# A change to a kernel

A Trainium2 kernel in Tile. Each change is traced through the code before it is run; then its result is given, and at the end why.

## The inputs

From the reference program:

~~~python
D_MODEL = 2048
BATCH = 1
SEQ = 256
DEPTH = 1
SB_HEADS = 8
SB_HEAD_DIM = 128
SB_WIDTH = SB_HEADS * SB_HEAD_DIM
SB_BLOCK = 128
SSD_D_INNER = 2048
SSD_HEAD_DIM = 64
SSD_HEADS = SSD_D_INNER // SSD_HEAD_DIM
SSD_GROUPS = 8
SSD_HEADS_PER_GROUP = SSD_HEADS // SSD_GROUPS
SSD_STATE = 128
SSD_CONV = 4
SSD_CHUNK = 256
SSD_CONV_CH = SSD_D_INNER + 2 * SSD_GROUPS * SSD_STATE
MEM_LEN = 256
MEM_HEADS = 4
MEM_HEAD_DIM = 256
MEM_WIDTH = MEM_HEADS * MEM_HEAD_DIM
N_BRANCHES = 3
NORM_EPS = 1e-6
IN_SPLITS = (SB_WIDTH, SB_WIDTH, SB_WIDTH, SB_WIDTH,
             SSD_D_INNER, SSD_CONV_CH, SSD_HEADS,
             MEM_WIDTH, MEM_WIDTH,
             N_BRANCHES * D_MODEL)
IN_WIDTH = sum(IN_SPLITS)
kernel_name = 'hybrid_stickbreak_ssd_memory_gated'
_drawn_inputs = setup_inputs
def setup_inputs(seed: int = 0) -> dict:
    key = jax.random.key(seed)
    ks = jax.random.split(key, 20)
    def dense(k, fan_in, fan_out):
        return jax.random.normal(k, (DEPTH, fan_in, fan_out), jnp.float32) * fan_in ** -0.5
    def gain(k, dim):
        return 1.0 + 0.02 * jax.random.normal(k, (DEPTH, dim), jnp.float32)
    dt0 = jnp.exp(jax.random.uniform(ks[8], (DEPTH, SSD_HEADS), jnp.float32,
                                     float(np.log(1e-3)), float(np.log(1e-1))))
    dt_bias = dt0 + jnp.log(-jnp.expm1(-dt0))
    a_log = jnp.log(jax.random.uniform(ks[9], (DEPTH, SSD_HEADS), jnp.float32, 1.0, 16.0))
    return {
        'x': jax.random.normal(ks[0], (BATCH, SEQ, D_MODEL), jnp.float32),
        'mem': jax.random.normal(ks[1], (BATCH, MEM_LEN, D_MODEL), jnp.float32),
        'norm_w': gain(ks[2], D_MODEL),
        'mem_norm_w': gain(ks[3], D_MODEL),
        'w_in': dense(ks[4], D_MODEL, IN_WIDTH),
        'b_gate': 0.01 * jax.random.normal(ks[5], (DEPTH, N_BRANCHES * D_MODEL), jnp.float32),
        'conv_w': jax.random.normal(ks[6], (DEPTH, SSD_CONV, SSD_CONV_CH), jnp.float32) * SSD_CONV ** -0.5,
        'conv_b': 0.01 * jax.random.normal(ks[7], (DEPTH, SSD_CONV_CH), jnp.float32),
        'dt_bias': dt_bias,
        'a_log': a_log,
        'd_skip': 1.0 + 0.1 * jax.random.normal(ks[10], (DEPTH, SSD_HEADS), jnp.float32),
        'ssd_norm_w': gain(ks[11], SSD_D_INNER),
        'w_mem_kv': dense(ks[12], D_MODEL, 2 * MEM_WIDTH),
        'w_branch_sb': dense(ks[13], SB_WIDTH, D_MODEL),
        'w_branch_ssd': dense(ks[14], SSD_D_INNER, D_MODEL),
        'w_branch_mem': dense(ks[15], MEM_WIDTH, D_MODEL),
        'w_out': dense(ks[16], D_MODEL, D_MODEL),
        'final_norm_w': 1.0 + 0.02 * jax.random.normal(ks[17], (D_MODEL,), jnp.float32),
    }
def setup_inputs(seed=0):
    import zlib
    import numpy as np
    out = dict(_drawn_inputs(seed))
    spreads = {}
    factors = {'norm_w': 3.555,
     'mem_norm_w': 8.0,
     'b_gate': 26.698,
     'conv_b': 58.076,
     'ssd_norm_w': 48.512,
     'final_norm_w': 8.01,
     'd_skip': 8.0}
    for name, (base, spread) in spreads.items():
        noise = np.random.default_rng([zlib.crc32(name.encode()), seed]).standard_normal(out[name].shape)
        drawn = base * np.exp(spread * noise) if base else spread * noise
        out[name] = __import__('jax').numpy.asarray(drawn.astype(out[name].dtype))
    for name, factor in factors.items():
        out[name] = (out[name] * factor).astype(out[name].dtype)
    return out
~~~

## The kernel

This version passes the check below. Lines that stand in the diff are not repeated here, as marked.

~~~python
import math
from collections import deque
from contextlib import ExitStack
import concourse.bass as bass
import concourse.tile as tile
from concourse import mybir
from concourse.masks import make_identity
from concourse._compat import with_exitstack
F32 = mybir.dt.float32
F32R = mybir.dt.float32r
AF = mybir.ActivationFunctionType
ALU = mybir.AluOpType
AX = mybir.AxisListType
P = 128
D = 2048
T = 256
NKT = D // P
GW = 512
KC = 2
EPS = 1e-6
RAWB = 4
NEG = -1.0e30
SB_HEADS = 8
MEM_HEADS = 4
SSD_GROUPS = 8
SSD_HEADS = 32
C_SBQ, C_SBK, C_SBV, C_SBZ = 0, 1024, 2048, 3072
C_SSDZ, C_XBC, C_DT = 4096, 6144, 10240
C_MEMQ, C_MEMZ, C_GATE = 10272, 11296, 12320
@with_exitstack
def trunk_kernel(
    ctx: ExitStack,
    tc: tile.TileContext,
    x, mem, norm_w, mem_norm_w, w_in, b_gate, conv_w, conv_b, dt_bias, a_log,
    d_skip, ssd_norm_w, w_mem_kv, w_branch_sb, w_branch_ssd, w_branch_mem,
    w_out, final_norm_w, out,
):
    nc = tc.nc
    const = ctx.enter_context(tc.tile_pool(name="const", bufs=1))
    big = ctx.enter_context(tc.tile_pool(name="big", bufs=16))
    stage = ctx.enter_context(tc.tile_pool(name="stage", bufs=3))
    tmp = ctx.enter_context(tc.tile_pool(name="tmp", bufs=2))
    sm = ctx.enter_context(tc.tile_pool(name="sm", bufs=4))
    dram = ctx.enter_context(tc.tile_pool(name="dram", bufs=1, space=bass.MemoryType.DRAM))
    psA = ctx.enter_context(tc.tile_pool(name="psA", bufs=4, space=bass.MemoryType.PSUM))
    psB = ctx.enter_context(tc.tile_pool(name="psB", bufs=4, space=bass.MemoryType.PSUM))
    cnt = [0]
    def nm(s):
        cnt[0] += 1
        return f"{s}_{cnt[0]}"
    def slot(shape, dt=F32, n="slot"):
        return big.tile(shape, dt, tag="slot", name=nm(n))
    def t4(shape, n="t4"):
        return tmp.tile(shape, F32, tag="t4", name=nm(n), bufs=3)
    def ta(shape, n):
        return tmp.tile(shape, F32, tag="ta", name=nm(n), bufs=3)
    def tb(shape, n):
        return tmp.tile(shape, F32, tag="tb", name=nm(n), bufs=4)
    def tq(shape, n):
        return tmp.tile(shape, F32, tag="tq", name=nm(n), bufs=2)
    def small(shape, n="small"):
        return sm.tile(shape, F32, tag="small", name=nm(n), bufs=12)
# ... lines 63 to 73 stand in the diff
    ones = const.tile([P, P], F32, name="ones")
# ... lines 75 to 87 stand in the diff
    lower = const.tile([P, P], F32, name="lower")
    nc.gpsimd.affine_select(out=lower, in_=ones, compare_op=ALU.is_ge, fill=0.0,
                            base=0, pattern=[[1, P]], channel_multiplier=-1)
    smask = const.tile([P, 3, P], F32, name="smask")
    nc.gpsimd.memset(smask, 0.0)
    for i in (0, 2):
        nc.gpsimd.affine_select(out=smask[:, i], in_=smask[:, 1], compare_op=ALU.is_gt,
                                fill=NEG, base=0, pattern=[[1, P]], channel_multiplier=-1)
    dmask = const.tile([P, P], F32, name="dmask")
    nc.gpsimd.affine_select(out=dmask, in_=smask[:, 1], compare_op=ALU.is_ge,
                            fill=NEG, base=0, pattern=[[1, P]], channel_multiplier=-1)
    hrow = const.tile([P, 3, SSD_HEADS], F32, name="hrow")
    for i, v in enumerate((dt_bias, a_log, d_skip)):
        nc.scalar.dma_start(hrow[:, i], v.partition_broadcast(P))
# ... lines 102 to 108 stand in the diff
        m = small([P, k], "ms")
        nc.gpsimd.tensor_scalar(m, ss, 1.0 / n, EPS, ALU.mult, ALU.add)
        nc.gpsimd.tensor_tensor(dst, m, mhalf[:, 0:k], ALU.pow)
    def split(hi, lo, src, scale=None):
        h32 = hi.bitcast(F32)
        if scale is None:
            nc.scalar.activation(hi, src, AF.Copy)
            nc.vector.tensor_tensor(lo, src, h32, ALU.subtract)
        else:
            nc.scalar.activation(hi, src, AF.Copy, scale=scale)
            nc.vector.scalar_tensor_tensor(lo, src, scale, h32, ALU.mult, ALU.subtract)
    class Cols:
        def __init__(self, nk, n):
            self.hi = [slot([P, 8, T], F32R, n + "h") for _ in range(nk // 8)]
# ... lines 123 to 184 stand in the diff
                nc.scalar.activation(dst[:, t, c0:c0 + GW], acc[t], AF.Copy,
                                     scale=scales[:, t:t + 1])
# ... lines 187 to 196 stand in the diff
        for j in range(2):
            for t in range(2):
                nc.tensor.transpose(ps[:, j, t * P:(t + 1) * P],
                                    rows[t][:, (k0 + j) * P:(k0 + j + 1) * P], ident)
# ... lines 201 to 215 stand in the diff
    xrows, xload = load_rows(x, "xrows")
    ss_m = const.tile([P, 2, 4], F32, name="ss_m")
    ss_x = const.tile([P, 2, 4], F32, name="ss_x")
# ... lines 219 to 260 stand in the diff
        for t in range(2):
            for d in range(2):
                nc.tensor.matmul(lg[:, t], qM[:, 2 * h + d, t * P:(t + 1) * P],
                                 kT[:, 2 * h + d], start=(d == 0), stop=(d == 1))
        yield
        mx = small([P, 2], "mx")
        nc.vector.tensor_reduce(mx, lg, AX.X, ALU.max)
        nmx = small([P, 2], "nmx")
# ... lines 269 to 279 stand in the diff
            for t in range(2):
                nc.tensor.transpose(pp[:, m, t * P:(t + 1) * P], pr[:, t, m * P:(m + 1) * P],
                                    ident)
        pT = tb([P, 2, T], "mpT")
# ... lines 284 to 329 stand in the diff
        nc.vector.tensor_tensor(z, r, r, ALU.mult)
        nc.vector.tensor_scalar(po, z, 2.0 / 19.0, 2.0 / 17.0, ALU.mult, ALU.add)
# ... lines 332 to 355 stand in the diff
        nc.tensor.matmul(lg[:, 0:256], kS[:, h, 0:P], qS[:, h], start=True, stop=True)
# ... lines 357 to 367 stand in the diff
        cu = bank([P, 3 * P], "scu")
        nc.tensor.matmul(cu[:, 0:128], upper, sp[:, 0:128], start=True, stop=True)
        nc.tensor.matmul(cu[:, 128:256], upper, sp[:, 128:256], start=True, stop=False)
        nc.tensor.matmul(cu[:, 128:256], ones, sp[:, 256:384], start=False, stop=True)
# ... lines 372 to 396 stand in the diff
            for t in range(2):
                nc.scalar.activation(zD[t][:, c0:c0 + GW], acc[t], AF.Copy,
                                     scale=rs_x[:, t:t + 1])
        return evac
# ... lines 401 to 443 stand in the diff
        xp = bank([P, 2, T], "xp")
        for b in range(2):
            i = 2 * g + b
            for t in range(2):
                nc.tensor.transpose(xp[:, t, b * P:(b + 1) * P],
                                    cT[i // 8][:, i % 8, t * P:(t + 1) * P], ident)
        acb = []
        for j in range(2):
            a = ta([P, 2, T], "acb")
            nc.sync.dma_start(a, acT[4 * g + 2 * j:4 * g + 2 * j + 2].partition_broadcast(P))
            acb.append(a)
        yield
        xn = tb([P, 2, T], "xn")
        nc.scalar.activation(xn, xp, AF.Copy)
        xs = tb([P, 2, T], "xs")
        xn4 = xn.rearrange("p t (h c) -> p t h c", c=64)
        for t in range(2):
            nc.gpsimd.tensor_tensor(xs.rearrange("p t (h c) -> p t h c", c=64)[:, t], xn4[:, t],
                                    dts[:, t, heads].unsqueeze(2).to_broadcast([P, 4, 64]),
                                    ALU.mult)
            nc.gpsimd.tensor_tensor(xn4[:, t], xn4[:, t],
                                    drow[:, heads].unsqueeze(2).to_broadcast([P, 4, 64]),
                                    ALU.mult)
        cb = bank([P, 3 * P], "cb")
        bT, cTT = cT[2], cT[3]
        nc.tensor.matmul(cb[:, 0:256], bT[:, g, 0:P], cTT[:, g], start=True, stop=True)
        nc.tensor.matmul(cb[:, 256:384], bT[:, g, P:T], cTT[:, g, P:T], start=True, stop=True)
        yield
        y = bank([P, 2, T], "y")
        for j in range(2):
            d = t4([P, 2, 3 * P], "dec")
            a = acb[j]
            am = tq([P, 2, T], "am")
            a4 = a.rearrange("p h (q t) -> p (h q) t", t=P)
            nc.gpsimd.tensor_tensor(am.rearrange("p h (q t) -> p (h q) t", t=P), a4,
                                    dmask.unsqueeze(1).to_broadcast([P, 4, P]), ALU.add)
            for e in range(2):
                hd = 4 * g + 2 * j + e
                n0, n1 = nac[:, 0, hd:hd + 1], nac[:, 1, hd:hd + 1]
                nc.scalar.activation(d[:, e, 0:P], am[:, e, 0:P], AF.Exp, bias=n0)
                nc.scalar.activation(d[:, e, P:T], a[:, e, P:T], AF.Exp, bias=n0)
                nc.scalar.activation(d[:, e, T:T + P], am[:, e, P:T], AF.Exp, bias=n1)
            nc.vector.tensor_tensor(d, d, cb.unsqueeze(1).to_broadcast([P, 2, 3 * P]), ALU.mult)
            yield
            for e in range(2):
                xc = slice((2 * j + e) * 64, (2 * j + e + 1) * 64)
                nc.tensor.matmul(y[:, 0, xc], d[:, e, 0:P], xs[:, 0, xc], start=True, stop=True)
                nc.tensor.matmul(y[:, 1, xc], d[:, e, P:T], xs[:, 0, xc], start=True, stop=False)
                nc.tensor.matmul(y[:, 1, xc], d[:, e, T:T + P], xs[:, 1, xc], start=False,
                                 stop=True)
            yield
        nc.vector.tensor_tensor(xn, y, xn, ALU.add)
        ss = small([P, 2], "gss")
        for t in range(2):
            nc.gpsimd.tensor_tensor(xn[:, t], xn[:, t], zD[t][:, cs], ALU.mult)
            nc.scalar.activation(xs[:, t], xn[:, t], AF.Square, accum_out=ss[:, t:t + 1])
        rs = small([P, 2], "grs")
        rsqrt_mean(rs, ss, T, 2)
# ... lines 502 to 527 stand in the diff
    def branch_evac(br, g, sig):
        cs = slice(g * GW, (g + 1) * GW)
        def evac(acc):
            for t in range(2):
                if br == 0:
                    nc.vector.tensor_tensor(merged[t][:, cs], acc[t], sig[:, t], ALU.mult)
                else:
                    nc.vector.tensor_tensor(sig[:, t], acc[t], sig[:, t], ALU.mult)
# ... lines 536 to 551 stand in the diff
        if br == 2:
# ... lines 553 to 570 stand in the diff
    ssy = const.tile([P, 2, 4], F32, name="ssy")
    def out_half(t, g, acc, xr):
        cs = slice(g * GW, (g + 1) * GW)
        nc.vector.tensor_tensor(yo[t][:, cs], acc, xr, ALU.add)
        junk = tq([P, GW], "junk")
        nc.scalar.activation(junk, yo[t][:, cs], AF.Square, accum_out=ssy[:, t, g:g + 1])
        if g < 3:
            nc.gpsimd.tensor_tensor(yo[t][:, cs], yo[t][:, cs], fw[:, cs], ALU.mult)
    def x_chunk(g):
        xr = t4([P, 2, GW], "xr")
        nc.scalar.dma_start(
            xr, x[:, g * GW:(g + 1) * GW].rearrange("(t p) n -> p t n", p=P))
        return xr
    def out_evac(g):
        xr = x_chunk(g)
        def evac(acc):
            for t in range(2):
                out_half(t, g, acc[t], xr[:, t])
        return evac
    for g in range(3):
        gemm(mT[0], NKT, w_out, g * GW, out_evac(g))
    g = 3
    xr = x_chunk(g)
    his, los = [], []
    for k0 in range(0, NKT, KC):
        if k0 % 4 == 0:
            his.append(slot([P, 4, GW], F32R, "wlh"))
            los.append(slot([P, 4, GW], F32R, "wll"))
        raw = load_chunk(w_out, g * GW, GW, k0, KC)
        split(his[-1][:, k0 % 4:k0 % 4 + KC], los[-1][:, k0 % 4:k0 % 4 + KC], raw)
    for t in range(2):
        acc = psA.tile([P, GW], F32, tag="acc", name=nm("acc"))
        tt = slice(t * P, (t + 1) * P)
        for kt in range(NKT):
            lh, ll = mT[0].at(kt)
            wh, wl = his[kt // 4][:, kt % 4], los[kt // 4][:, kt % 4]
            nc.tensor.matmul(acc, lh[:, tt], wh, start=(kt == 0), stop=False)
            nc.tensor.matmul(acc, lh[:, tt], wl, start=False, stop=False)
            nc.tensor.matmul(acc, ll[:, tt], wh, start=False, stop=(kt == NKT - 1))
        out_half(t, g, acc, xr[:, t])
        s1 = small([P, 1], "fs")
        nc.vector.tensor_reduce(s1, ssy[:, t], AX.X, ALU.add)
        rs = small([P, 1], "frs")
        rsqrt_mean(rs, s1, D, 1)
        for q in (3, 0, 1, 2):
            cs = slice(q * GW, (q + 1) * GW)
            if q == 3:
                nc.vector.scalar_tensor_tensor(yo[t][:, cs], yo[t][:, cs], rs, fw[:, cs],
                                               ALU.mult, ALU.mult)
            elif q == 1:
                nc.vector.tensor_scalar(yo[t][:, cs], yo[t][:, cs], rs, None, ALU.mult)
            else:
                nc.scalar.activation(yo[t][:, cs], yo[t][:, cs], AF.Copy, scale=rs)
            eng = nc.sync if q % 2 else nc.scalar
            eng.dma_start(out[t * P:(t + 1) * P, cs], yo[t][:, cs])
_INS = ['x', 'mem', 'norm_w', 'mem_norm_w', 'w_in', 'b_gate', 'conv_w', 'conv_b', 'dt_bias',
        'a_log', 'd_skip', 'ssd_norm_w', 'w_mem_kv', 'w_branch_sb', 'w_branch_ssd',
        'w_branch_mem', 'w_out', 'final_norm_w']
_OUT = ((T, D), 'float32')
def kernel(**inputs):
    import numpy as _np
    import concourse.bacc as _bacc
    from concourse.bass_utils import run_bass_kernel_spmd as _run
    nc = _bacc.Bacc("TRN2", target_bir_lowering=False, num_devices=1)
    arrays, args = {}, []
    for name in _INS:
        a = _np.ascontiguousarray(inputs[name])
        if name != 'final_norm_w':
            a = a.reshape(a.shape[1:])
        arrays[f"in_{name}_dram"] = a
        args.append(nc.dram_tensor(f"in_{name}_dram", a.shape, mybir.dt.from_np(a.dtype),
                                   kind="ExternalInput").ap())
    o = nc.dram_tensor("out_0_dram", _OUT[0], F32, kind="ExternalOutput").ap()
    with tile.TileContext(nc) as tc:
        trunk_kernel(tc, *args, o)
    r = _run(nc, [arrays], core_ids=[0])
    return r.results[0]["out_0_dram"].reshape(1, T, D)
~~~

## The check

Each version is built for the chip and then run in the instruction-level simulator with its race detector on. The run must end, and the outputs must be finite and agree with the reference within bounds. A version can fail by a data race, a semaphore race, a deadlock, NaN or inf, wrong values, a read of memory that it has not written, or a refusal by the build. The simulator fills memory that was never written with NaN and refuses most reads of bytes that still belong to an earlier tile. Tile gives a tile its slot at its first write; tiles of one tag take their slots in the order in which the code first writes them, while other ready work may be reordered; a deadlock over slots is found when the kernel is built.

## Change 1, to the kernel above

~~~diff
--- before.py
+++ after.py
@@ -63,11 +63,12 @@
     def bank(shape, n="bank"):
         return psB.tile(shape, F32, tag="bank", name=nm(n))
     vrows_a = tb([P, P], "vrows_a")
-    vrows_b = tb([80, P], "vrows_b")
-    nc.scalar.dma_start(vrows_b[0:16], mem_norm_w.rearrange("(r c) -> r c", c=P))
-    nc.scalar.dma_start(vrows_b[16:32], norm_w.rearrange("(r c) -> r c", c=P))
-    nc.scalar.dma_start(vrows_b[32:48], ssd_norm_w.rearrange("(r c) -> r c", c=P))
-    nc.scalar.dma_start(vrows_b[48:80], conv_b.rearrange("(r c) -> r c", c=P))
+    vrows_b = tb([64, P], "vrows_b")
+    vrows_m = tb([16, P], "vrows_m")
+    nc.scalar.dma_start(vrows_m, mem_norm_w.rearrange("(r c) -> r c", c=P))
+    nc.scalar.dma_start(vrows_b[0:16], norm_w.rearrange("(r c) -> r c", c=P))
+    nc.scalar.dma_start(vrows_b[16:32], ssd_norm_w.rearrange("(r c) -> r c", c=P))
+    nc.scalar.dma_start(vrows_b[32:64], conv_b.rearrange("(r c) -> r c", c=P))
     nc.scalar.dma_start(vrows_a, conv_w.rearrange("j (r c) -> (j r) c", c=P))
     ident = const.tile([P, P], F32, name="ident")
     make_identity(nc, ident)
@@ -75,13 +76,13 @@
     nc.gpsimd.memset(ones, 1.0)
     mhalf = const.tile([P, 8], F32, name="mhalf")
     nc.gpsimd.memset(mhalf, -0.5)
-    vecs = const.tile([P, 80], F32, name="vecs")
+    memw = const.tile([P, 16], F32, name="memw")
+    vecs = const.tile([P, 64], F32, name="vecs")
     convw = const.tile([P, 4, 32], F32, name="convw")
-    vp = bank([P, 512], "vp")
-    nc.tensor.transpose(vp[:, 0:80], vrows_b, ident[0:80, 0:80])
-    nc.vector.tensor_copy(vecs, vp[:, 0:80])
-    memw, normw = vecs[:, 0:16], vecs[:, 16:32]
-    ssdw, convb = vecs[:, 32:48], vecs[:, 48:80]
+    normw, ssdw, convb = vecs[:, 0:16], vecs[:, 16:32], vecs[:, 32:64]
+    vp = bank([P, 16], "vp")
+    nc.tensor.transpose(vp, vrows_m, ident[0:16, 0:16])
+    nc.vector.tensor_copy(memw, vp)
     upper = const.tile([P, P], F32, name="upper")
     nc.gpsimd.affine_select(out=upper, in_=ones, compare_op=ALU.is_gt, fill=0.0,
                             base=0, pattern=[[-1, P]], channel_multiplier=1)
@@ -102,7 +103,8 @@
     dtb, arow, drow = hrow[:, 0], hrow[:, 1], hrow[:, 2]
     rs_mem = const.tile([P, 2], F32, name="rs_mem")
     rs_x = const.tile([P, 2], F32, name="rs_x")
-    rs_q = const.tile([P, 2], F32, name="rs_q")
+    rbc_m = const.tile([P, T], F32, name="rbc_m")
+    rbc_x = const.tile([P, T], F32, name="rbc_x")
     dts = const.tile([P, 2, SSD_HEADS], F32, name="dts")
     nac = const.tile([P, 2, SSD_HEADS], F32, name="nac")
     def rsqrt_mean(dst, ss, n, k):
@@ -123,62 +125,77 @@
             self.lo = [slot([P, 8, T], F32R, n + "l") for _ in range(nk // 8)]
         def at(self, kt):
             return self.hi[kt // 8][:, kt % 8], self.lo[kt // 8][:, kt % 8]
-    background = deque()
-    def pump(n=1):
-        for _ in range(n):
-            if not background:
+    lanes = [deque(), deque()]
+    post = deque()
+    turn = [0]
+    def advance(lane):
+        while lane:
+            try:
+                next(lane[0])
                 return
-            g = background.popleft()
-            try:
-                next(g)
-                background.insert(min(1, len(background)), g)
             except StopIteration:
-                pass
+                lane.popleft()
+    def pump():
+        turn[0] += 1
+        if post:
+            post.popleft()()
+        advance(lanes[turn[0] % 2])
     def drain():
-        while background:
+        while lanes[0] or lanes[1] or post:
             pump()
     def load_chunk(w, c0, width, k0, kc):
         raw = stage.tile([P, kc, width], F32, tag="raw", name=nm("raw"), bufs=RAWB)
         nc.sync.dma_start(
             raw, w[k0 * P:(k0 + kc) * P, c0:c0 + width].rearrange("(k p) n -> p k n", p=P))
         return raw
-    def gemm(lhs, nk, w, c0, evac, width=GW, kc=KC, before=None, pumps=1):
+    def gemm(lhs, nk, w, c0, evac, cols=False, before=None, pumps=True):
         acc = [psA.tile([P, GW], F32, tag="acc", name=nm("acc")) for _ in range(2)]
-        for k0 in range(0, nk, kc):
+        for k0 in range(0, nk, KC):
             if before is not None:
                 before(k0)
-            raw = load_chunk(w, c0, width, k0, kc)
-            wh = stage.tile([P, kc, width], F32R, tag="wh", name=nm("wh"))
-            wl = stage.tile([P, kc, width], F32R, tag="wl", name=nm("wl"))
+            raw = load_chunk(w, c0, GW, k0, KC)
+            wh = stage.tile([P, KC, GW], F32R, tag="wh", name=nm("wh"))
+            wl = stage.tile([P, KC, GW], F32R, tag="wl", name=nm("wl"))
             split(wh, wl, raw)
-            for j in range(kc):
+            for j in range(KC):
                 kt = k0 + j
                 lh, ll = lhs.at(kt)
+                first, last = kt == 0, kt == nk - 1
+                if cols:
+                    for b in range(4):
+                        a = acc[b // 2][:, (b % 2) * T:(b % 2 + 1) * T]
+                        bs = slice(b * P, (b + 1) * P)
+                        nc.tensor.matmul(a, wh[:, j, bs], lh, start=first and b % 2 == 0,
+                                         stop=False, skip_group_check=True)
+                        nc.tensor.matmul(a, wh[:, j, bs], ll, start=False, stop=False,
+                                         skip_group_check=True)
+                        nc.tensor.matmul(a, wl[:, j, bs], lh, start=False, stop=last,
+                                         skip_group_check=True)
+                    continue
                 for t in range(2):
-                    a = acc[t][:, 0:width]
+                    a = acc[t]
                     tt = slice(t * P, (t + 1) * P)
-                    nc.tensor.matmul(a, lh[:, tt], wh[:, j], start=(kt == 0), stop=False)
+                    nc.tensor.matmul(a, lh[:, tt], wh[:, j], start=first, stop=False)
                     nc.tensor.matmul(a, lh[:, tt], wl[:, j], start=False, stop=False)
-                    nc.tensor.matmul(a, ll[:, tt], wh[:, j], start=False, stop=(kt == nk - 1))
-            pump(pumps)
+                    nc.tensor.matmul(a, ll[:, tt], wh[:, j], start=False, stop=last)
+            if pumps:
+                pump()
+        if cols:
+            acc = [a.rearrange("p (b t) -> p b t", t=T) for a in acc]
         evac(acc)
-    def natural(acc, scales):
-        n = t4([P, 2, GW], "nat")
-        for t in range(2):
-            nc.scalar.activation(n[:, t], acc[t], AF.Copy, scale=scales[:, t:t + 1])
-        return n
-    def to_cols(dst, b0, scales):
+    def to_cols(dst, b0, scale):
         def evac(acc):
-            n = natural(acc, scales)
             for pr in range(2):
-                ps = bank([P, 2, T], "tc")
-                for b in range(2):
-                    for t in range(2):
-                        blk = (2 * pr + b) * P
-                        nc.tensor.transpose(ps[:, b, t * P:(t + 1) * P],
-                                            n[:, t, blk:blk + P], ident)
-                nc.vector.tensor_copy(dst[:, b0 + 2 * pr:b0 + 2 * pr + 2], ps)
+                nc.vector.tensor_tensor(dst[:, b0 + 2 * pr:b0 + 2 * pr + 2], acc[pr],
+                                        scale.unsqueeze(1).to_broadcast([P, 2, T]), ALU.mult)
         return evac
+    def spread(dst, rs):
+        dg = tq([P, 2, P], "dg")
+        ps = bank([P, T], "rbc")
+        for t in range(2):
+            nc.vector.tensor_scalar(dg[:, t], ident, rs[:, t:t + 1], None, ALU.mult)
+            nc.tensor.matmul(ps[:, t * P:(t + 1) * P], ones, dg[:, t], start=True, stop=True)
+        nc.vector.tensor_copy(dst, ps)
     def to_rows(dst, c0, scales):
         def evac(acc):
             for t in range(2):
@@ -187,10 +204,9 @@
         return evac
     def load_rows(src, n):
         rows = [slot([P, D], F32, n) for _ in range(2)]
-        def part(q):
-            for t in range(2):
-                nc.sync.dma_start(rows[t][:, q * 512:(q + 1) * 512],
-                                  src[t * P:(t + 1) * P, q * 512:(q + 1) * 512])
+        def part(c0, c1):
+            for t in range(2):
+                nc.sync.dma_start(rows[t][:, c0:c1], src[t * P:(t + 1) * P, c0:c1])
         return rows, part
     def rows_to_cols(rows, dst, w, k0):
         ps = bank([P, 2, T], "xt")
@@ -201,15 +217,15 @@
         for j in range(2):
             hi, lo = dst.at(k0 + j)
             split(hi, lo, ps[:, j], scale=w[:, k0 + j:k0 + j + 1])
-    def row_scales(rows, dst, q, ss):
+    def row_squares(rows, ss, q):
         for t in range(2):
             junk = tq([P, 512], "junk")
             nc.scalar.activation(junk, rows[t][:, q * 512:(q + 1) * 512], AF.Square,
                                  accum_out=ss[:, t, q:q + 1])
-        if q == 3:
-            s1 = small([P, 2], "s1")
-            nc.vector.tensor_reduce(s1, ss, AX.X, ALU.add)
-            rsqrt_mean(dst, s1, D, 2)
+    def row_scales(dst, ss):
+        s1 = small([P, 2], "s1")
+        nc.vector.tensor_reduce(s1, ss, AX.X, ALU.add)
+        rsqrt_mean(dst, s1, D, 2)
     memT = Cols(NKT, "memT")
     hT = Cols(NKT, "hT")
     mrows, mload = load_rows(mem, "mrows")
@@ -219,42 +235,51 @@
     kT = slot([P, 8, T], F32, "kT")
     vM = slot([P, 2, 1024], F32, "vM")
     def before0(k0):
-        if k0 % 4 == 0:
-            mload(k0 // 4)
+        if k0 < 4:
+            mload(k0 * P, (k0 + 2) * P)
+        elif k0 % 4 == 0:
+            mload(k0 * P, (k0 + 4) * P)
         rows_to_cols(mrows, memT, memw, k0)
-        if k0 % 4 == 2:
-            row_scales(mrows, rs_mem, k0 // 4, ss_m)
+        if k0 >= 8:
+            row_squares(mrows, ss_m, (k0 - 8) // 2)
     def x_steps():
-        nc.tensor.transpose(vp[:, 80:208], vrows_a, ident)
-        nc.vector.tensor_copy(convw.rearrange("p a b -> p (a b)"), vp[:, 80:208])
-        for q in range(4):
-            xload(q)
+        ps = bank([P, P], "cwp")
+        nc.tensor.transpose(ps, vrows_a, ident)
+        nc.vector.tensor_copy(convw.rearrange("p a b -> p (a b)"), ps)
+        ps = bank([P, 64], "vecp")
+        nc.tensor.transpose(ps, vrows_b, ident[0:64, 0:64])
+        nc.vector.tensor_copy(vecs, ps)
+        spread(rbc_m, rs_mem)
         yield
         for k0 in range(0, NKT, 2):
             rows_to_cols(xrows, hT, normw, k0)
-            if k0 % 4 == 2:
-                row_scales(xrows, rs_x, k0 // 4, ss_x)
+            if k0 >= 8:
+                row_squares(xrows, ss_x, (k0 - 8) // 2)
             yield
-        nc.vector.tensor_scalar(rs_q, rs_x, SB_SCALE, None, ALU.mult)
-    SB_SCALE = 128.0 ** -0.5
-    gemm(memT, NKT, w_mem_kv, 0, to_cols(kT, 0, rs_mem), before=before0, pumps=0)
-    background.append(x_steps())
-    gemm(memT, NKT, w_mem_kv, 512, to_cols(kT, 4, rs_mem))
+        row_scales(rs_x, ss_x)
+        spread(rbc_x, rs_x)
+    gemm(memT, NKT, w_mem_kv, 1024, to_rows(vM, 0, rs_mem), before=before0, pumps=False)
+    row_scales(rs_mem, ss_m)
+    for q in range(4):
+        xload(q * 512, (q + 1) * 512)
+    lanes[0].append(x_steps())
+    gemm(memT, NKT, w_mem_kv, 1024 + GW, to_rows(vM, GW, rs_mem))
     for g in range(2):
-        gemm(memT, NKT, w_mem_kv, 1024 + g * GW, to_rows(vM, g * GW, rs_mem))
+        gemm(memT, NKT, w_mem_kv, g * GW, to_cols(kT, 4 * g, rbc_m), cols=True)
     drain()
+    wdt = tb([P, NKT, SSD_HEADS], "wdt")
+    nc.sync.dma_start(wdt, w_in[:, C_DT:C_DT + SSD_HEADS].rearrange("(k p) n -> p k n", p=P))
     qM = slot([P, 8, T], F32, "qM")
-    zM = slot([P, 2, 1024], F32, "zM")
-    for g in range(2):
-        gemm(hT, NKT, w_in, C_MEMQ + g * GW, to_cols(qM, 4 * g, rs_x))
-    for g in range(2):
-        gemm(hT, NKT, w_in, C_MEMZ + g * GW, to_rows(zM, g * GW, rs_x))
-    zS = slot([P, 2, 1024], F32, "zS")
-    for g in range(2):
-        gemm(hT, NKT, w_in, C_SBZ + g * GW, to_rows(zS, g * GW, rs_x))
+    zM = slot([P, 8, T], F32, "zM")
+    zS = slot([P, 8, T], F32, "zS")
+    for dst, c0 in ((qM, C_MEMQ), (zM, C_MEMZ), (zS, C_SBZ)):
+        for g in range(2):
+            gemm(hT, NKT, w_in, c0 + g * GW, to_cols(dst, 4 * g, rbc_x), cols=True)
     for z in (zM, zS):
-        for t in range(2):
-            nc.scalar.activation(z[:, t], z[:, t], AF.Silu)
+        for q in range(2):
+            ins = nc.scalar.activation(z[:, 4 * q:4 * q + 4], z[:, 4 * q:4 * q + 4], AF.Silu)
+    with tc.issue_after(ins.ins):
+        explog = nc.scalar.preload_act_table_set("natural_log_exp_and_others")
     oM = Cols(8, "oM")
     def mem_head(h):
         lg = bank([P, 2, T], "mlg")
@@ -269,11 +294,14 @@
         nc.vector.tensor_scalar(nmx, mx, -1.0 / 16.0, None, ALU.mult)
         pr = ta([P, 2, T], "mpr")
         sums = small([P, 2], "sums")
-        for t in range(2):
-            nc.scalar.activation(pr[:, t], lg[:, t], AF.Exp, bias=nmx[:, t:t + 1],
-                                 scale=1.0 / 16.0, accum_out=sums[:, t:t + 1])
+        with tc.issue_after(explog.ins):
+            for t in range(2):
+                nc.scalar.activation(pr[:, t], lg[:, t], AF.Exp, bias=nmx[:, t:t + 1],
+                                     scale=1.0 / 16.0, accum_out=sums[:, t:t + 1])
         rec = small([P, 2], "rec")
         nc.vector.reciprocal(rec, sums)
+        for t in range(2):
+            nc.vector.tensor_scalar(pr[:, t], pr[:, t], rec[:, t:t + 1], None, ALU.mult)
         yield
         pp = bank([P, 2, T], "mpp")
         for m in range(2):
@@ -284,46 +312,39 @@
         nc.vector.tensor_copy(pT, pp)
         yield
         po = bank([P, 2, T], "mpo")
-        for t in range(2):
+        for d in range(2):
             for m in range(2):
-                nc.tensor.matmul(po[:, t], pT[:, m, t * P:(t + 1) * P],
-                                 vM[:, m, h * T:(h + 1) * T], start=(m == 0), stop=(m == 1))
+                c = h * T + d * P
+                nc.tensor.matmul(po[:, d], vM[:, m, c:c + P], pT[:, m],
+                                 start=(m == 0), stop=(m == 1))
         yield
         o = tq([P, 2, T], "mo")
-        for t in range(2):
-            nc.vector.scalar_tensor_tensor(o[:, t], po[:, t], rec[:, t:t + 1],
-                                           zM[:, t, h * T:(h + 1) * T], ALU.mult, ALU.mult)
-        yield
-        ot = bank([P, 2, T], "mot")
-        for b in range(2):
-            for t in range(2):
-                nc.tensor.transpose(ot[:, b, t * P:(t + 1) * P], o[:, t, b * P:(b + 1) * P],
-                                    ident)
-        split(oM.hi[0][:, 2 * h:2 * h + 2], oM.lo[0][:, 2 * h:2 * h + 2], ot)
-        yield
-    for h in range(MEM_HEADS):
-        background.append(mem_head(h))
-    qS = slot([P, 8, T], F32, "qS")
-    kS = slot([P, 8, T], F32, "kS")
-    vS = slot([P, 2, 1024], F32, "vS")
-    for g in range(2):
-        gemm(hT, NKT, w_in, C_SBQ + g * GW, to_cols(qS, 4 * g, rs_q))
-    for g in range(2):
-        gemm(hT, NKT, w_in, C_SBK + g * GW, to_cols(kS, 4 * g, rs_x))
-    for g in range(2):
-        gemm(hT, NKT, w_in, C_SBV + g * GW, to_rows(vS, g * GW, rs_x))
-    drain()
+        nc.vector.tensor_tensor(o, po, zM[:, 2 * h:2 * h + 2], ALU.mult)
+        split(oM.hi[0][:, 2 * h:2 * h + 2], oM.lo[0][:, 2 * h:2 * h + 2], o)
+        yield
     acT = dram.tile([SSD_HEADS, T], F32, name="acT")
-    def dt_evac(acc):
-        w = t4([P, 7, 2, SSD_HEADS], "dtw")
+    def dt_steps():
+        acc = bank([P, 2, SSD_HEADS], "dtp")
+        for k0 in range(0, NKT, 2):
+            for kt in (k0, k0 + 1):
+                for t in range(2):
+                    for i, part in enumerate(hT.at(kt)):
+                        nc.tensor.matmul(acc[:, t], part[:, t * P:(t + 1) * P].bitcast(F32),
+                                         wdt[:, kt], start=(kt + t + i == 0),
+                                         stop=(kt == NKT - 1 and i == 1),
+                                         skip_group_check=True)
+            yield
+        w = t4([P, 8, 2, SSD_HEADS], "dtw")
         xv, ab, den, r, z, po, adt = (w[:, i] for i in range(7))
         for t in range(2):
-            nc.vector.scalar_tensor_tensor(xv[:, t], acc[t][:, 0:32], rs_x[:, t:t + 1], dtb,
+            nc.vector.scalar_tensor_tensor(xv[:, t], acc[:, t], rs_x[:, t:t + 1], dtb,
                                            ALU.mult, ALU.add)
+        av = w[:, 7, 0]
         nc.scalar.activation(ab, xv, AF.Abs)
-        nc.scalar.activation(ab, ab, AF.Exp, scale=-1.0)
-        av = small([P, SSD_HEADS], "av")
-        nc.scalar.activation(av, arow, AF.Exp)
+        with tc.issue_after(explog.ins):
+            nc.scalar.activation(ab, ab, AF.Exp, scale=-1.0)
+            nc.scalar.activation(av, arow, AF.Exp)
+        yield
         nc.vector.tensor_scalar(den, ab, 2.0, None, ALU.add)
         nc.vector.reciprocal(r, den)
         nc.vector.tensor_tensor(r, r, ab, ALU.mult)
@@ -332,24 +353,42 @@
         for k in range(15, 0, -2):
             nc.vector.tensor_tensor(po, po, z, ALU.mult)
             nc.vector.tensor_scalar(po, po, 2.0 / k, None, ALU.add)
+            if k % 4 == 3:
+                yield
         nc.vector.tensor_tensor(po, po, r, ALU.mult)
         nc.vector.scalar_tensor_tensor(dts.rearrange("p a b -> p (a b)"),
                                        xv.rearrange("p a b -> p (a b)"), 0.0,
                                        po.rearrange("p a b -> p (a b)"), ALU.max, ALU.add)
         nc.vector.tensor_tensor(adt, dts, av.unsqueeze(1).to_broadcast([P, 2, SSD_HEADS]),
                                 ALU.mult)
+        yield
         ps = bank([P, 512], "acps")
         nc.tensor.matmul(ps[:, 0:32], lower, adt[:, 0], start=True, stop=True)
         nc.tensor.matmul(ps[:, 32:64], ones, adt[:, 0], start=True, stop=False)
         nc.tensor.matmul(ps[:, 32:64], lower, adt[:, 1], start=False, stop=True)
         nc.vector.tensor_copy(nac.rearrange("p a b -> p (a b)"), ps[:, 0:64])
+        yield
         pt = bank([SSD_HEADS, T], "act")
         for t in range(2):
             nc.tensor.transpose(pt[:, t * P:(t + 1) * P], nac[:, t], ident)
         at = tq([SSD_HEADS, T], "at")
         nc.vector.tensor_scalar(at, pt, -1.0, None, ALU.mult)
         nc.scalar.dma_start(acT, at)
+        yield
+    lanes[0].append(dt_steps())
+    for h in range(MEM_HEADS):
+        lanes[1 - h % 2].append(mem_head(h))
+    qS = slot([P, 8, T], F32, "qS")
+    kS = slot([P, 8, T], F32, "kS")
+    vS = slot([P, 2, 1024], F32, "vS")
+    for g in range(2):
+        gemm(hT, NKT, w_in, C_SBQ + g * GW, to_cols(qS, 4 * g, rbc_x), cols=True)
+    for g in range(2):
+        gemm(hT, NKT, w_in, C_SBK + g * GW, to_cols(kS, 4 * g, rbc_x), cols=True)
+    for g in range(2):
+        gemm(hT, NKT, w_in, C_SBV + g * GW, to_rows(vS, g * GW, rs_x))
     oS = Cols(8, "oS")
+    sb_last = []
     def sb_head(h):
         hs = slice(h * P, (h + 1) * P)
         lg = bank([P, 3 * P], "slg")
@@ -357,11 +396,13 @@
         nc.tensor.matmul(lg[:, 256:384], kS[:, h, P:T], qS[:, h, P:T], start=True, stop=True)
         yield
         lm = ta([P, 3 * P], "lm")
-        nc.vector.tensor_tensor(lm, lg, smask.rearrange("p a b -> p (a b)"), ALU.add)
+        nc.vector.scalar_tensor_tensor(lm, lg, 128.0 ** -0.5,
+                                       smask.rearrange("p a b -> p (a b)"), ALU.mult, ALU.add)
         sp = tb([P, 3 * P], "sp")
         nc.scalar.activation(sp, lm, AF.Abs)
-        nc.scalar.activation(sp, sp, AF.Exp, scale=-1.0)
-        nc.scalar.activation(sp, sp, AF.Ln, bias=ones[:, 0:1])
+        with tc.issue_after(explog.ins):
+            nc.scalar.activation(sp, sp, AF.Exp, scale=-1.0)
+            nc.scalar.activation(sp, sp, AF.Ln, bias=ones[:, 0:1])
         nc.vector.scalar_tensor_tensor(sp, lm, 0.0, sp, ALU.max, ALU.add)
         nc.gpsimd.tensor_tensor(lm, lm, sp, ALU.subtract)
         yield
@@ -372,25 +413,21 @@
         nc.tensor.matmul(cu[:, 256:384], upper, sp[:, 256:384], start=True, stop=True)
         yield
         nc.vector.tensor_tensor(lm, lm, cu, ALU.subtract)
-        nc.scalar.activation(lm, lm, AF.Exp)
-        yield
-        po = bank([P, 2, P], "spo")
-        nc.tensor.matmul(po[:, 0], lm[:, 0:128], vS[:, 0, hs], start=True, stop=True)
-        nc.tensor.matmul(po[:, 1], lm[:, 128:256], vS[:, 0, hs], start=True, stop=False)
-        nc.tensor.matmul(po[:, 1], lm[:, 256:384], vS[:, 1, hs], start=False, stop=True)
-        yield
-        o = tq([P, 2, P], "so")
-        nc.vector.tensor_tensor(o, po, zS[:, :, hs], ALU.mult)
-        yield
-        ot = bank([P, T], "sot")
-        for t in range(2):
-            nc.tensor.transpose(ot[:, t * P:(t + 1) * P], o[:, t], ident)
-        split(oS.hi[0][:, h], oS.lo[0][:, h], ot)
-        yield
-    nc.scalar.preload_act_table_set("natural_log_exp_and_others")
-    gemm(hT, NKT, w_in, C_DT, dt_evac, width=SSD_HEADS, kc=NKT)
+        with tc.issue_after(explog.ins):
+            sb_last.append(nc.scalar.activation(lm, lm, AF.Exp))
+        yield
+        po = bank([P, T], "spo")
+        nc.tensor.matmul(po, vS[:, 0, hs], lm[:, 0:256], start=True, stop=False,
+                         skip_group_check=True)
+        nc.tensor.matmul(po[:, P:T], vS[:, 1, hs], lm[:, 256:384], start=False, stop=True,
+                         skip_group_check=True)
+        yield
+        o = tq([P, T], "so")
+        nc.vector.tensor_tensor(o, po, zS[:, h], ALU.mult)
+        split(oS.hi[0][:, h], oS.lo[0][:, h], o)
+        yield
     for h in range(SB_HEADS):
-        background.append(sb_head(h))
+        lanes[h % 2].append(sb_head(h))
     zD = [slot([P, D], F32, "zD") for _ in range(2)]
     def z_evac(c0):
         def evac(acc):
@@ -401,43 +438,40 @@
     for g in range(4):
         gemm(hT, NKT, w_in, C_SSDZ + g * GW, z_evac(g * GW))
     cT = [slot([P, 8, T], F32, "cT") for _ in range(4)]
-    def conv_steps(n, g, pr):
-        ps = bank([P, 2, T], "cv")
-        for b in range(2):
-            for t in range(2):
-                blk = (2 * pr + b) * P
-                nc.tensor.transpose(ps[:, b, t * P:(t + 1) * P], n[:, t, blk:blk + P], ident)
-        for b in range(2):
-            i = 4 * g + 2 * pr + b
-            u = ps[:, b]
-            a = cT[i // 8][:, i % 8]
-            nc.scalar.activation(a, u, AF.Identity, bias=convb[:, i:i + 1],
-                                 scale=convw[:, 3, i:i + 1])
-            for s in range(1, 4):
-                nc.vector.scalar_tensor_tensor(a[:, s:T], u[:, 0:T - s],
-                                               convw[:, 3 - s, i:i + 1], a[:, s:T],
-                                               ALU.mult, ALU.add)
     def conv_evac(g):
         def evac(acc):
-            n = natural(acc, rs_x)
             for pr in range(2):
-                conv_steps(n, g, pr)
+                u2 = tq([P, 2, T], "cu")
+                nc.vector.tensor_tensor(u2, acc[pr], rbc_x.unsqueeze(1).to_broadcast([P, 2, T]),
+                                        ALU.mult)
+                post.append(lambda pr=pr, u2=u2: taps(u2, g, pr))
+        def taps(u2, g, pr):
+            for b in range(2):
+                i = 4 * g + 2 * pr + b
+                u = u2[:, b]
+                a = cT[i // 8][:, i % 8]
+                nc.scalar.activation(a, u, AF.Identity, bias=convb[:, i:i + 1],
+                                     scale=convw[:, 3, i:i + 1])
+                for s in range(1, 4):
+                    nc.vector.scalar_tensor_tensor(a[:, s:T], u[:, 0:T - s],
+                                                   convw[:, 3 - s, i:i + 1], a[:, s:T],
+                                                   ALU.mult, ALU.add)
         return evac
+    def silu(a):
+        while len(sb_last) < SB_HEADS:
+            yield
+        with tc.issue_after(sb_last[-1].ins):
+            nc.scalar.activation(a, a, AF.Silu)
+        yield
+    for i, g in enumerate((4, 5, 6, 7, 0, 1, 2, 3)):
+        gemm(hT, NKT, w_in, C_XBC + g * GW, conv_evac(g), cols=True)
+        if i < 4:
+            lanes[i % 2].append(silu(zD[i // 2][:, (i % 2) * 1024:(i % 2 + 1) * 1024]))
+    while post:
+        pump()
     for g in (4, 5, 6, 7, 0, 1, 2, 3):
-        gemm(hT, NKT, w_in, C_XBC + g * GW, conv_evac(g))
-    drain()
+        lanes[g % 2].append(silu(cT[g // 2][:, 4 * (g % 2):4 * (g % 2) + 4]))
     oD = []
-    def silu_steps():
-        for z in zD:
-            for q in range(2):
-                nc.scalar.activation(z[:, q * 1024:(q + 1) * 1024],
-                                     z[:, q * 1024:(q + 1) * 1024], AF.Silu)
-                yield
-        for c in (2, 3, 0, 1):
-            for q in range(2):
-                nc.scalar.activation(cT[c][:, 4 * q:4 * q + 4], cT[c][:, 4 * q:4 * q + 4],
-                                     AF.Silu)
-                yield
     def ssd_group(g):
         heads = slice(4 * g, 4 * g + 4)
         cs = slice(g * T, (g + 1) * T)
@@ -502,26 +536,37 @@
         for t in range(2):
             nc.scalar.activation(zD[t][:, cs], xn[:, t], AF.Copy, scale=rs[:, t:t + 1])
         yield
-    def ssd_cols():
-        for g in range(SSD_GROUPS):
-            ot = bank([P, 2, T], "dot")
-            for b in range(2):
-                c = (2 * g + b) * P
-                for t in range(2):
-                    nc.tensor.transpose(ot[:, b, t * P:(t + 1) * P], zD[t][:, c:c + P], ident)
-            for b in range(2):
-                hi, lo = oD[0].at(2 * g + b)
-                split(hi, lo, ot[:, b], scale=ssdw[:, 2 * g + b:2 * g + b + 1])
-            yield
-    background.append(silu_steps())
+    def ssd_cols(g):
+        if not oD:
+            oD.append(Cols(NKT, "oD"))
+        ot = bank([P, 2, T], "dot")
+        for b in range(2):
+            c = (2 * g + b) * P
+            for t in range(2):
+                nc.tensor.transpose(ot[:, b, t * P:(t + 1) * P], zD[t][:, c:c + P], ident)
+        for b in range(2):
+            hi, lo = oD[0].at(2 * g + b)
+            split(hi, lo, ot[:, b], scale=ssdw[:, 2 * g + b:2 * g + b + 1])
+        yield
+    for i in range(SSD_GROUPS):
+        lanes[i % 2].append(ssd_group(i))
+    for i in range(SSD_GROUPS):
+        lanes[i % 2].append(ssd_cols(i))
     merged = [slot([P, D], F32, "merged") for _ in range(2)]
     mT = []
+    def merged_cols(k0):
+        ps = bank([P, 2, T], "mt")
+        for j in range(2):
+            for t in range(2):
+                nc.tensor.transpose(ps[:, j, t * P:(t + 1) * P],
+                                    merged[t][:, (k0 + j) * P:(k0 + j + 1) * P], ident)
+        split(mT[0].hi[k0 // 8][:, k0 % 8:k0 % 8 + 2], mT[0].lo[k0 // 8][:, k0 % 8:k0 % 8 + 2],
+              ps)
     def gate_evac(c0, sig):
-        gb = tmp.tile([P, GW], F32, tag="gb", name=nm("gb"), bufs=1)
-        nc.scalar.dma_start(gb, b_gate[c0:c0 + GW].partition_broadcast(P))
+        nc.scalar.dma_start(sig[:, 0], b_gate[c0:c0 + GW].partition_broadcast(P))
         def evac(acc):
-            for t in range(2):
-                nc.vector.scalar_tensor_tensor(sig[:, t], acc[t], rs_x[:, t:t + 1], gb,
+            for t in (1, 0):
+                nc.vector.scalar_tensor_tensor(sig[:, t], acc[t], rs_x[:, t:t + 1], sig[:, 0],
                                                ALU.mult, ALU.add)
             nc.scalar.activation(sig, sig, AF.Sigmoid)
         return evac
@@ -536,16 +581,9 @@
                     nc.gpsimd.tensor_tensor(merged[t][:, cs], merged[t][:, cs], sig[:, t],
                                             ALU.add)
             if br == 2:
+                post.append(lambda: None)
                 for pr in range(2):
-                    ps = bank([P, 2, T], "mt")
-                    k0 = 4 * g + 2 * pr
-                    for j in range(2):
-                        for t in range(2):
-                            nc.tensor.transpose(ps[:, j, t * P:(t + 1) * P],
-                                                merged[t][:, (k0 + j) * P:(k0 + j + 1) * P],
-                                                ident)
-                    split(mT[0].hi[k0 // 8][:, k0 % 8:k0 % 8 + 2],
-                          mT[0].lo[k0 // 8][:, k0 % 8:k0 % 8 + 2], ps)
+                    post.append(lambda pr=pr: merged_cols(4 * g + 2 * pr))
         return evac
     branches = ((4096, oM, 8, w_branch_mem), (0, oS, 8, w_branch_sb), (2048, None, 16, w_branch_ssd))
     for br, (g0, src, nk, wb) in enumerate(branches):
@@ -553,18 +591,10 @@
             drain()
             mT.append(Cols(NKT, "mT"))
             src = oD[0]
-        if br == 1:
-            drain()
-            oD.append(Cols(NKT, "oD"))
-            background.append(ssd_cols())
         for g in range(4):
             sig = t4([P, 2, GW], "sig")
             gemm(hT, NKT, w_in, C_GATE + g0 + g * GW, gate_evac(g0 + g * GW, sig))
             gemm(src, nk, wb, g * GW, branch_evac(br, g, sig))
-            if br == 0 and g == 0:
-                drain()
-                for i in range(SSD_GROUPS):
-                    background.append(ssd_group(i))
     yo = [slot([P, D], F32, "yo") for _ in range(2)]
     fw = slot([P, D], F32, "fw")
     nc.scalar.dma_start(fw, final_norm_w.partition_broadcast(P))
~~~

### Trace

**1. The diff, hunk by hunk.**
- Hunk 1: `vrows_b` shrinks to [64, P]. A new `vrows_m` [16, P] joins tag `tb`.
- Hunk 2: `memw` is its own const tile, `vecs` is [P, 64], and bank `vp` is [P, 16].
- Hunk 3: `rs_q` goes; `rbc_m` and `rbc_x` [P, T] come.
- Hunk 4: two `lanes` and a `post` queue; `gemm` gains `cols`; `to_cols` scales from PSUM; `spread` is new.
- Hunks 5-6: `part(c0, c1)`; `row_scales` is split into `row_squares` and `row_scales`.
- Hunk 7: new load schedule, `x_steps`, order of the memory gemms, `wdt` in `tb`, `explog`.
- Hunks 8-9: `mem_head` normalises `pr` and writes transposed output; `dt_steps` becomes a generator holding one bank.
- Hunks 10-12: `sb_head` output is transposed; `sb_last`; conv taps go through `post`; `silu` generators.
- Hunks 13-15: `ssd_cols(g)`, `merged_cols` through `post`, bias loaded into `sig[:, 0]`, drains removed.

**2. Start-up vectors.** `nc.tensor.transpose(vp, vrows_m, ident[0:16, 0:16])` turns [16, P] into [P, 16], copied to `memw` before `before0` uses it. `vecs` is filled inside `x_steps` before its first `rows_to_cols(xrows, hT, normw, k0)`. The slices 0:16, 16:32 and 32:64 match the three DMA row ranges. `tb` holds three tiles of four. These operands all have writers ahead of them.

**3. Cols accumulation.** Does the second half of each bank lose its sum? At kt=0, b=0 sends `start=True`, which clears the bank's written-bits; b=1 writes columns 256:512 with start=False, where the bits are clear, so it overwrites. At kt=7 every matmul adds. At kt=15 nothing clears. b=2 and b=3 repeat this in `acc[1]`. The PSUM page of the Trainium skill gives exactly this idiom: only the first matmul issued in the bank clears, and the groups use disjoint columns. The output is [wcol, token], 256 fp32 wide, and the halves are sound.

**4. Memory loads and squares.** `mload` covers 0:256 at k0=0, 256:512 at k0=2, 512:1024 at k0=4, 1024:1536 at k0=8 and 1536:2048 at k0=12. `row_squares` runs q=0 at k0=8, q=1 at 10, q=2 at 12 and q=3 at 14. Each q's columns are already requested, so `ss_m` is full after k0=14.

**5. Who writes `rs_mem` before its first read?** The old `row_scales` ended with `if q == 3:` and `rsqrt_mean(dst, s1, D, 2)`, called from `before0` at k0=14, inside the gemm and ahead of its `evac(acc)`. The new `before0` calls only `row_squares(mrows, ss_m, (k0 - 8) // 2)`, which stops at `ss`.

The new sequence is:
`gemm(memT, NKT, w_mem_kv, 1024, to_rows(vM, 0, rs_mem), before=before0, pumps=False)`
`row_scales(rs_mem, ss_m)`

With k0=0, 8 and 14 run by hand, no trip writes `rs_mem`, and `pumps=False` keeps any generator out. The gemm's last line is `evac(acc)`. `to_rows` then emits, for t=0 and t=1, `nc.scalar.activation(dst[:, t, c0:c0 + GW], acc[t], AF.Copy, scale=scales[:, t:t + 1])` with `scales` = `rs_mem`. Python emits these two reads before `row_scales` is called.

**6. Could dependency tracking or an unseen line save it?** The dependency is taken in trace order, so a read traced first can only become a write-after-read edge; it does not wait for the later write. `rs_mem` is a fresh const tile, created just before with no memset in the hunk. The left-out lines contain only unchanged code; the old writer of `rs_mem` was `row_scales`, whose whole definition is printed. `ss_m` is a different tile. The bytes read as the [P, 1] scale are therefore unwritten, and the tile has not even had the first write that gives it a slot. `vM[:, :, 0:512]` would inherit the bad scale.

**7. The x side, by comparison.** `x_steps` ends with `row_scales(rs_x, ss_x)` and `spread(rbc_x, rs_x)`, and `drain()` runs before the first hT gemm. `rbc_m` is written in the first `x_steps` trip, after `row_scales(rs_mem, ss_m)` and before the kT gemms. These orders hold; only the first memory evac is early.

**8. Slots of tag `slot` (16).** When `zD` is first written, lane 0 owed 16+5+5=26 steps and had 24 from six gemms, so its last two fall in the first C_SSDZ gemm before the evac. Live once `oS` is written too: hT 4, zS, oM 2, qS, kS, vS, oS 2, zD 2, making 14. `cT[0]` comes in the fifth conv gemm; lane 0 needs 10 more sb steps and gets 4 per gemm, so they end in the third. With `merged` the sum is hT 4, oM 2, oS 2, zD 2, cT 4, merged 2 = 16. `oD` comes after 32 lane steps, past the 24 of branch 0, when oM and cT are released. It fits.

**9. Other tags.** Tag `bank` peaks at two `cb` and two `y`, four of four. Tag `t4` peaks at two `dec` and one `sig`, three of three. Tag `ta` wants four `acb` with three slots: the fourth DMA waits for the first lane's `a` of j=0, whose readers need nothing of the fourth tile and can be issued ahead of it. `tq` at the first conv pump holds one remaining `u2`. No cycle appears.

**10. Deferred work.** After branch 2, g=3, `post` holds the empty lambda, `merged_cols(12)` and `merged_cols(14)`. The first w_out gemm pumps them after k0=0, 2 and 4, before kt=12 is read. The lambdas bind `pr`, and `g` is a parameter. In `gate_evac`, t=1 is computed before t=0 overwrites the bias. In `silu`, the edge is taken only once eight entries exist.

**11. Transposed heads.** `vM[:, m, c:c + P]` against `pT[:, m]` gives [channel, token]; `pr` is already multiplied by `rec`. In `sb_head`, the start=True matmul covers all 256 columns and the second adds to P:T, the causal half. The dt bank clears once at kt=t=i=0. Values agree there.

**12. Weighing.** One fault stands, and it is in trace order, so every schedule meets it: the first evacuation of `vM` scales by `rs_mem` before anything has written it. It comes in the first gemm, ahead of all other suspects. NaN downstream would be its consequence; the unwritten read comes first. The forecast is a failure as a read of never-written memory.

Verdict before the run: it reads memory that it has not written, or goes out of bounds (chance of passing: 3 in 100).

### Result

The version read memory that it had not written, or went out of bounds.

~~~text
RuntimeError: Attempt to read data for sbuf tensor rs_mem_121 (id: 20) accessed memory that's uninitialized
~~~

## Trying a fix

Step 5 found this fault: `rs_mem_121` in the message is its `rs_mem`, read unwritten by the first `vM` evacuation. The repair must write it before that `evac(acc)`; `before0` at k0=14, once `row_squares` has filled q=3, is the earliest complete point.

~~~diff
--- before.py
+++ after.py
@@ -243,4 +243,6 @@
         if k0 >= 8:
             row_squares(mrows, ss_m, (k0 - 8) // 2)
+        if k0 == 14:
+            row_scales(rs_mem, ss_m)
     def x_steps():
         ps = bank([P, P], "cwp")
@@ -260,5 +262,4 @@
         spread(rbc_x, rs_x)
     gemm(memT, NKT, w_mem_kv, 1024, to_rows(vM, 0, rs_mem), before=before0, pumps=False)
-    row_scales(rs_mem, ss_m)
     for q in range(4):
         xload(q * 512, (q + 1) * 512)
~~~

All four column groups of `ss_m` are filled by k0=14, so `rs_mem` is complete ahead of both evacuation reads and of `spread(rbc_m, rs_mem)`. It is still written once, and the two `small` tiles add nothing to the count. `ta` asks for four `acb` tiles from three slots, and `slot` reaches 16 of 16. Both appear to fit in release order, so a pass is likely. Chance of passing: 83 in 100.

The patched version passed the check.

The run confirms that `rs_mem` is now written before the `vM` evacuations, and that the slot demands named in the forecast build and end without a deadlock; the patched version was not run on a chip. The patch cures the fault: it adds no ordering edge beyond the one that the reads need and keeps the split of `row_squares` from `row_scales`. It gives up only the call's place after the gemm. The x side needs no such move.

## Why change 1 failed

The rule that decides the case is that a tracked dependency feeds a read only from writes traced before it. It comes from the way Tile records accesses, and both runs agree with it. Before the change the reduction inside the `before` hook protected these lines.

A chip would likely be harmed too (inferred, not run): the check that stopped the run is the simulator's, and the first half of `vM` would be scaled by whatever bytes lay in that SBUF space.

The trace in hindsight. Step 5 decided it, by running `before0` by hand at k0=0, 8 and 14; step 6 closed the rescue by dependency tracking.

Step 1 is false in its numbering. "Hunks 10-12" are said to hold the conv taps and `silu`, and "Hunks 13-15" the removed drains; the diff has sixteen hunks, with conv and `silu` in the thirteenth and the last drain removals in the sixteenth. Step 6 is false in "created just before": `rs_mem` is declared well above, ahead of `rsqrt_mean` and `Cols`. Step 8 is false in placing `cT[0]` in the fifth conv gemm: that gemm's evac only queues the taps in `post`, and the sixth gemm's pumps first write `cT[0]`; the sb steps still end earlier, so its conclusion stands.

Recounted, 26 against 24 steps, 14 and 16 slots, and 32 against 24 all hold. The patched version passes with the slot and bank use of later phases unchanged, which settles those doubts. No second fault showed.

To carry over. When a statistic's final reduction is moved out of a per-chunk hook, check that its call still precedes the evacuation callback that runs inside the same gemm call. A tracked dependency orders a read only after writes traced before it.
